# A change to a kernel

A Trainium2 kernel in raw Bass. Each change is traced through the code before it is run; then its result is given, and at the end why.

## The inputs

From the reference program:

~~~python
D_MODEL = 1024
BATCH = 1
SEQ = 512
DEPTH = 2
DEC_BATCH = 1
DEC_SEQ = 64
PAST_LEN = 256
CHUNK = 64
N_A = DEPTH // 2
N_B = DEPTH - N_A
A_HEADS = 16
Q_LORA = 384
KV_LORA = 256
NOPE_DIM = 64
ROPE_DIM = 32
V_DIM = 64
QK_DIM = NOPE_DIM + ROPE_DIM
ROPE_THETA = 10000.0
Q_BLOCK = 128
B_HEADS = 16
B_HEAD_DIM = D_MODEL // B_HEADS
LEFT_CHUNKS = 8
B_WINDOW = LEFT_CHUNKS * CHUNK
REL_CLIP = 128
P_HEADS = 8
N_KEYS = 128
N_EXPERTS = N_KEYS * N_KEYS
P_DKEY = 128
P_HALF = P_DKEY // 2
P_TOPK = 16
PEER_BLOCK = 128
NEG = -1e30
kernel_name = "yoco_mla_band_peer_stream_step"
_drawn_inputs = setup_inputs
def setup_inputs(seed: int = 0) -> dict:
    key = jax.random.key(seed)
    ks = iter(jax.random.split(key, 48))
    def nrm(shape, scale):
        return jax.random.normal(next(ks), shape, jnp.float32) * scale
    def gain(shape):
        return 1.0 + nrm(shape, 0.05)
    D = D_MODEL
    b_cache = min(B_WINDOW, PAST_LEN)
    return {
        "x_prompt": nrm((BATCH, SEQ, D), 1.0),
        "x_sample": nrm((DEC_BATCH, DEC_SEQ, D), 1.0),
        "c_prompt": nrm((BATCH, D), 1.0),
        "c_sample": nrm((DEC_BATCH, D), 1.0),
        "cache_a_ckv": nrm((N_A, DEC_BATCH, PAST_LEN, KV_LORA), 1.0),
        "cache_a_krope": nrm((N_A, DEC_BATCH, PAST_LEN, ROPE_DIM), 1.0),
        "cache_b_k": nrm((DEC_BATCH, b_cache, B_HEADS, B_HEAD_DIM), 1.0),
        "cache_b_v": nrm((DEC_BATCH, b_cache, B_HEADS, B_HEAD_DIM), 1.0),
        "ada_w": nrm((DEPTH, D, 6 * D), 0.5 * D ** -0.5),
        "ada_b": nrm((DEPTH, 6 * D), 0.02),
        "norm_mix_w": gain((DEPTH, D)),
        "norm_ffn_w": gain((DEPTH, D)),
        "a_w_in": nrm((N_A, D, Q_LORA + KV_LORA + ROPE_DIM), D ** -0.5),
        "a_q_lora_norm": gain((N_A, Q_LORA)),
        "a_kv_lora_norm": gain((N_A, KV_LORA)),
        "a_w_uq": nrm((N_A, Q_LORA, A_HEADS * QK_DIM), Q_LORA ** -0.5),
        "a_w_ukv": nrm((N_A, KV_LORA, A_HEADS * (NOPE_DIM + V_DIM)), KV_LORA ** -0.5),
        "a_q_norm": gain((N_A, QK_DIM)),
        "a_k_norm": gain((N_A, QK_DIM)),
        "a_w_o": nrm((N_A, A_HEADS * V_DIM, D), (A_HEADS * V_DIM) ** -0.5),
        "kv_ada_w": nrm((D, 2 * D), 0.5 * D ** -0.5),
        "kv_ada_b": nrm((2 * D,), 0.02),
        "kv_norm_w": gain((D,)),
        "b_w_kv": nrm((D, 2 * B_HEADS * B_HEAD_DIM), D ** -0.5),
        "b_k_norm": gain((B_HEAD_DIM,)),
        "b_w_q": nrm((N_B, D, B_HEADS * B_HEAD_DIM), D ** -0.5),
        "b_q_norm": gain((N_B, B_HEAD_DIM)),
        "b_rel_bias": nrm((N_B, B_HEADS, 2 * REL_CLIP + 1), 0.5),
        "b_w_o": nrm((N_B, B_HEADS * B_HEAD_DIM, D), (B_HEADS * B_HEAD_DIM) ** -0.5),
        "p_w_q": nrm((DEPTH, D, P_HEADS * P_DKEY), D ** -0.5),
        "p_subkeys": nrm((DEPTH, P_HEADS, 2, N_KEYS, P_HALF), P_HALF ** -0.5),
        "p_u": nrm((DEPTH, N_EXPERTS, D), D ** -0.5),
        "p_v": nrm((DEPTH, N_EXPERTS, D), P_HEADS ** -0.5),
    }
def setup_inputs(seed=0):
    import zlib
    import numpy as np
    out = dict(_drawn_inputs(seed))
    spreads = {}
    factors = {'cache_a_krope': 3.75,
     'norm_ffn_w': 2.802,
     'a_q_lora_norm': 8.0,
     'a_q_norm': 8.0,
     'a_k_norm': 8.0,
     'b_q_norm': 8.0,
     'b_rel_bias': 2.943}
    for name, (base, spread) in spreads.items():
        noise = np.random.default_rng([zlib.crc32(name.encode()), seed]).standard_normal(out[name].shape)
        drawn = base * np.exp(spread * noise) if base else spread * noise
        out[name] = __import__('jax').numpy.asarray(drawn.astype(out[name].dtype))
    for name, factor in factors.items():
        out[name] = (out[name] * factor).astype(out[name].dtype)
    return out
~~~

## The kernel

This version passes the check below. Parts that the changes do not touch are left out, as marked.

~~~python
from contextlib import ExitStack
import numpy as np
import concourse.bass as bass
from concourse import mybir
F32 = mybir.dt.float32
U32 = mybir.dt.uint32
ALU = mybir.AluOpType
ACT = mybir.ActivationFunctionType
AX = mybir.AxisListType
D = 1024
C = D // 128
SEQ = 512
DEC = 64
PAST = 256
CHUNK = 64
HEADS = 16
Q_LORA = 384
KV_LORA = 256
NOPE = 64
ROPE = 32
HALF = ROPE // 2
QK = NOPE + ROPE
# ... lines 23 to 26 left out
PH = 8
NKEYS = 128
TOPK = 16
# ... lines 30 to 33 left out
TILES = 5
PT = SEQ // 128
ROWS = [128] * PT + [DEC]
# ... lines 37 to 40 left out
V_SLOTS = 8
STRIDE = 32
WINDOW = 64
EXPERTS = PH * TOPK
COLS = [EXPERTS] * PT + [EXPERTS // 2]
FIRST = 4
STRIP = 512
ORDER = [PT] + list(range(PT))
# ... lines 49 to 51 left out
def build(nc, a, o):
    ctx = ExitStack()
    with ctx:
# ... lines 55 to 57 left out
        def sem(name):
            if name not in sem_names:
                sem_names[name] = ctx.enter_context(nc.semaphore(name))
            return sem_names[name]
        X = sb("X", TILES * D)
        G = sb("G", 2 * D)
        A = sb("A", 43936)
# ... lines 65 to 88 left out
        ringA = [A[:, 22560 + 1792 * b:24352 + 1792 * b] for b in range(2)]
        ringB = [A[:, 22560 + 1152 * b:23712 + 1152 * b] for b in range(2)]
        strips = [A[:, 24864 + STRIP * b:24864 + STRIP * (b + 1)] for b in range(2)]
# ... lines 92 to 103 left out
        cand, rest = temps[:, 0:256], temps[:, D:D + 256]
# ... lines 105 to 113 left out
        soft = A[:, 42272:42400]
# ... lines 115 to 163 left out
        qA_dram = scratch("qA_scratch", TILES, HEADS, QK, 128)
        kA_dram = [scratch("kAp_scratch", HEADS, QK, SEQ), scratch("kAs_scratch", HEADS, QK, PAST + DEC)]
        vA_dram = [scratch("vAp_scratch", C, 128, PT, 128), scratch("vAs_scratch", C, 128, 3, 128)]
        qB_dram = scratch("qB_scratch", TILES, C, 128, 128)
        kB_dram = [scratch("kBp_scratch", C, 128, SEQ), scratch("kBs_scratch", C, 128, DEC)]
        vB_dram = [scratch("vBp_scratch", C, 128, PT, 128), scratch("vBs_scratch", C, DEC, 128)]
        def unit(layer, k):
            return layer * TILES + k
        def u_at(u):
# ... lines 173 to 188 stand in the diff
            n = keys_of(t)
# ... lines 190 to 197 left out
        def pull(side, n=1):
            for _ in range(n):
                next(side, None)
        block = ctx.enter_context(nc.Block())
        @block.sync
        def _(sp):
            def load(dst, src, name, **kw):
                sp.dma_start(dst, src, **kw).then_inc(sem(name), 16)
# ... lines 206 to 209 left out
            with sp.Fori(0, ADA_BLOCKS // 4) as r:
                for b in range(4):
                    sp.wait_ge(sem("ada_freed"), r * 4 + b + 1)
                    sp.dma_start(ada_w[b], a["ada_w"][bass.ds(r * 4 + b, 1), :, :].rearrange("a p (c n) -> (a p) c n", c=C)).then_inc(sem(f"ada_w{b}_loaded"), 16)
# ... lines 214 to 222 left out
            sp.wait_ge(sem("ada_freed"), ADA_BLOCKS + 2)
            load(w_in, a["w_in"].rearrange("(p c) n -> p c n", c=C), "w_in_loaded")
            sp.wait_ge(sem("ada_freed"), ADA_BLOCKS + 4)
# ... lines 226 to 228 left out
            sp.wait_ge(sem("mods_summed"), ADA_BLOCKS + 4)
            load(mod_dram.rearrange("s j n -> s (j n)"), ada_bias, "mods_stored")
            sp.wait_ge(sem("mods_stored"), 16)
# ... lines 232 to 235 left out
            def store_keys_A(kind, k):
# ... lines 237 to 239 left out
                sp.wait_ge(sem("v_copied"), n + 1)
                load(vA_dram[s][:, 0:r, b, :].rearrange("g p n -> p g n"), Vst[0:r, :].rearrange("p (g n) -> p g n", g=C), "vA_stored")
                sp.wait_ge(sem("keysT_copied"), n + 1)
                load(kA_dram[s][:, :, 128 * b:128 * b + r].rearrange("h p n -> p h n"), KTst[0:QK, :, 0:r], "kA_stored")
            for k in range(2):
                if k == 1:
                    sp.wait_ge(sem("keys_normed"), 1)
                    sp.wait_ge(sem("keys_multiplied"), 1)
# ... lines 248 to 250 left out
            for i, t in enumerate(ORDER):
                r = ROWS[t]
                sp.wait_ge(sem("latents_normed"), i + 1)
                ckv, kr = (o["ckv_p"][rows_of(t), :], o["kr_p"][rows_of(t), :]) if t < PT else (o["ckv_s"], o["kr_s"])
# ... lines 255 to 257 left out
                sp.wait_ge(sem("qT_copied"), i + 1)
                load(qA_dram[t, :, :, 0:r].rearrange("h p n -> p h n"), qT[0:QK, :, 0:r], "qA_stored")
# ... lines 260 to 301 stand in the diff
                if layer == 0:
                    sp.wait_ge(sem("vA_stored"), 16 * len(KEYS_A))
                    sp.wait_ge(sem("kA_stored"), 16 * len(KEYS_A))
# ... lines 305 to 320 stand in the diff
                    break
                sp.wait_ge(sem("mixed"), TILES)
                gate_row(G_mix, "mix1", 1, "mix_gate_loaded")
                load(rows_r[:, 0:2 * BD], a["bqk"].partition_broadcast(128), "bqk_loaded")
                sp.wait_ge(sem("pq_multiplied"), 2 * TILES)
                load(w_k, a["w_kv"][:, 0:D].rearrange("(p c) n -> p c n", c=C), "w_k_loaded")
                sp.wait_ge(sem("experts_added"), TILES)
# ... lines 328 to 332 left out
                for i, t in enumerate(ORDER):
                    r = ROWS[t]
                    dk, dv = (o["bk_p"][rows_of(t), :], o["bv_p"][rows_of(t), :]) if t < PT else (o["bk_s"][PAST - DEC:, :], o["bv_s"][PAST - DEC:, :])
                    sp.wait_ge(sem("bk_normed"), i + 1)
                    load(dk, kn_b[0:r, :], "bk_stored")
                    sp.wait_ge(sem("bv_copied"), i + 1)
# ... lines 339 to 341 left out
                    sp.wait_ge(sem("bkT_copied"), i + 1)
                    load(kB_dram[0][:, :, rows_of(t)].rearrange("g p n -> p g n") if t < PT else kB_dram[1].rearrange("g p n -> p g n"),
                         kTst[:, :, 0:r], "kB_stored")
                    sp.wait_ge(sem("bqT_copied"), i + 1)
                    load(qB_dram[t, :, :, 0:r].rearrange("g p n -> p g n"), qTst[:, :, 0:r], "qB_stored")
                sp.wait_ge(sem("bq_turned"), TILES)
                for name in ("bk_stored", "bv_stored", "vB_stored", "kB_stored", "qB_stored"):
                    sp.wait_ge(sem(name), 16 * TILES)
            for k, t in enumerate(ORDER):
                sp.wait_ge(sem("experts_added"), unit(1, k) + 1)
                load(o["y_p"][rows_of(t), :] if t < PT else o["y_s"], xt[t][0:ROWS[t], :], "y_stored")
            sp.wait_ge(sem("y_stored"), 16 * TILES)
            sp.wait_ge(sem("kept_past_stored"), 32)
        @block.tensor
        def _(pe):
# ... lines 357 to 370 left out
            with pe.Fori(0, ADA_BLOCKS // 4) as g:
                for b in range(4):
                    pe.wait_ge(sem("mods_summed"), g * 4 + b + 1)
                    pe.wait_ge(sem(f"ada_w{b}_loaded"), (g + 1) * 16)
# ... lines 375 to 402 left out
            for i, t in enumerate(ORDER):
# ... lines 404 to 426 left out
                for h in range(HEADS):
                    ins = pe.transpose(P[0:QK, h // 4, (h % 4) * 128:(h % 4) * 128 + r], qn[0:r, h, :], ident[0:r, 0:r])
# ... lines 429 to 431 left out
            def attention(layer, k):
                t, u = ORDER[k], unit(layer, k)
# ... lines 434 to 444 stand in the diff
                            ring = ringA[pair % 2][0:QK, :]
                            lhs = ring[:, 1536 + 128 * (i % 2):1536 + 128 * (i % 2) + r]
                            rhs = ring[:, 512 * (i % 2):512 * (i % 2) + nk]
                        else:
                            ring = ringB[pair % 2][64 * (i % 2):64 * (i % 2) + 64, :]
                            lhs, rhs = ring[:, 1024:1024 + r], ring[:, 0:nk]
                        masked = layer == 0 and t < PT
                        ins = pe.matmul(P[0:r, n % 2, 0:nk], lhs, rhs, start=True, stop=not masked, skip_group_check=True)
                        if masked:
# ... lines 454 to 461 stand in the diff
                        for b, size in enumerate(bl):
# ... lines 463 to 471 stand in the diff
                        V = (ringA[pair % 2][:, 1024:1536] if layer == 0 else ringB[pair % 2][:, 512:1024]).rearrange("p (b n) -> p b n", n=128)
                        p0 = 64 * (h % 2)
                        for b, size in enumerate(bl):
# ... lines 475 to 483 stand in the diff
            def out_chunk(layer, k, c):
                t, u = ORDER[k], unit(layer, k)
                r, pair = ROWS[t], C * u + c
# ... lines 487 to 493 stand in the diff
                ins.then_inc(sem("out_chunks"), 1)
            def select(layer, k):
                t, u = ORDER[k], unit(layer, k)
                turn_norm(f"ffn{layer}", t)
                pe.wait_ge(sem("hT_ready"), norm_at[f"ffn{layer}", t] + 1)
                for c in range(C):
                    ins = pe.transpose(P[:, 2 + c // 4, (c % 4) * 128:(c % 4) * 128 + 128], hT[:, c, :], ident[:, :])
# ... lines 501 to 506 stand in the diff
                    ins.then_inc(sem("pq_multiplied"), 1)
                    yield
                pe.wait_ge(sem("pq_copied"), u + 1)
                pe.wait_ge(sem("h_row_ready"), u + 1)
                for c in range(C):
                    ins = pe.transpose(P[:, c // 4, (c % 4) * 128:(c % 4) * 128 + 128], qsb[:, c * 128:(c + 1) * 128], ident[:, :])
                ins.then_inc(sem("pq_turned"), 1)
                yield
                pe.wait_ge(sem("pqT_copied"), u + 1)
                pe.wait_ge(sem("skT_loaded"), 16 * (layer + 1))
                for g in range(2 * PH):
                    h, half = g // 2, g % 2
                    ins = pe.matmul(P[:, 2 + 2 * (h // 4) + half, (h % 4) * 128:(h % 4) * 128 + 128],
                                    qTp[64 * half:64 * half + 64, h, :], skT[64 * half:64 * half + 64, h, :], start=True, stop=True,
                                    skip_group_check=True)
                ins.then_inc(sem("key_scores_ready"), 1)
                yield
# ... lines 524 to 529 stand in the diff
                    for i in range(2):
# ... lines 531 to 533 left out
            def turn_weights(layer, k):
                t, u = ORDER[k], unit(layer, k)
                pe.wait_ge(sem("weights_ready"), u + 1)
                if t < PT:
                    ins = pe.transpose(P[:, 3, 0:128], weight[:, 0:128], ident[:, :])
                else:
                    for i in range(2):
# ... lines 541 to 583 stand in the diff
                r = ROWS[t]
# ... lines 585 to 610 left out
                ins.then_inc(sem("bq_turned"), 1)
# ... lines 612 to 619 stand in the diff
            step = Chain(act, "act_steps")
            row_sum = stat[:, 32:48]
            def squares(kind, t):
                r, k = ROWS[t], ORDER.index(t)
# ... lines 624 to 627 left out
                done, count = {"mix0": ("mixed", 0), "ffn0": ("mixed", k + 1), "mid": ("experts_added", k + 1), "ffn1": ("mixed", TILES + k + 1)}[kind]
# ... lines 629 to 633 left out
            act.activation(cT[:, 2 * C:4 * C], cT[:, 0:2 * C], ACT.Exp, scale=-1.0).then_inc(sem("c_exp"), 1)
            act.wait_ge(sem("eps_ready"), 1)
            def keys_A(kind, k):
# ... lines 637 to 648 left out
                act.activation(stat[0:r, 48:64], stat[0:r, 32:48], ACT.Sqrt, scale=1.0 / QK, bias=eps[0:r, :]).then_inc(sem("keys_rms"), 1)
# ... lines 650 to 653 left out
            for i, t in enumerate(ORDER):
# ... lines 655 to 673 left out
                act.activation(stat[0:r, 80:96], stat[0:r, 64:80], ACT.Sqrt, scale=1.0 / QK, bias=eps[0:r, :]).then_inc(sem("q_rms"), 1)
                act.wait_ge(sem("q_turned"), i + 1)
                for b in range(4):
                    ins = act.copy(qT[0:QK, 4 * b:4 * b + 4, 0:r], P[0:QK, b, :].rearrange("p (c n) -> p c n", c=4)[:, :, 0:r])
                ins.then_inc(sem("qT_copied"), 1)
# ... lines 679 to 685 stand in the diff
                        if n >= 2:
                            act.wait_ge(sem("probs_turned"), n - 1)
# ... lines 688 to 695 stand in the diff
                        full = sum(size == 128 for size in bl)
                        src = P[:, 2, :].rearrange("p (b n) -> p b n", n=128)
                        ins = act.copy(probT[m % 2][:, 0:full, 0:r], src[:, 0:full, 0:r])
# ... lines 699 to 706 stand in the diff
                            act.wait_ge(sem("out_chunks"), C * u)
                        act.copy(oT[:, c, 0:r], P[:, 3, 0:r]).then_inc(sem("heads_copied"), 1)
                    yield
            def select(layer, k):
                t, u = ORDER[k], unit(layer, k)
                squares(f"ffn{layer}", t)
                act.wait_ge(sem("h_turned_back"), u + 1)
                for b in range(2):
# ... lines 715 to 721 stand in the diff
                    act.wait_ge(sem("pq_multiplied"), 2 * u + b + 1)
                    ins = act.copy(qsb[:, 512 * b:512 * b + 512], P[:, 4 + b, :])
                ins.then_inc(sem("pq_copied"), 1)
                act.wait_ge(sem("pq_turned"), u + 1)
                act.wait_ge(sem("out_chunks"), C * (u + 1))
                for b in range(2):
                    ins = act.copy(qTp[:, 4 * b:4 * b + 4, :], P[:, b, :].rearrange("p (c n) -> p c n", c=4))
                ins.then_inc(sem("pqT_copied"), 1)
                act.wait_ge(sem("key_scores_ready"), u + 1)
# ... lines 731 to 742 stand in the diff
                act.wait_ge(sem("dots_done"), u_at(u) + n)
# ... lines 744 to 761 stand in the diff
                r = ROWS[t]
# ... lines 763 to 786 left out
                for b in range(2):
# ... lines 788 to 795 stand in the diff
            step = Chain(dve, "dve_steps")
# ... lines 797 to 799 left out
            def divide(kind, t):
                r, i = ROWS[t], norm_at[kind, t]
# ... lines 802 to 879 left out
            for i, t in enumerate(ORDER):
# ... lines 881 to 894 left out
                dve.tensor_reduce(stat[0:r, 64:80], qT_r[0:r, 0:HEADS * QK].rearrange("p (h e) -> p h e", h=HEADS), AX.X, ALU.add).then_inc(sem("q_squares_summed"), 1)
# ... lines 896 to 903 left out
                rotate(qn, r, t if t < PT else 2).then_inc(sem("q_normed"), 1)
                dve.wait_ge(sem("q_normed"), i + 1)
                copy_keys_A("new", t)
            def attention(layer, k):
                t, u = ORDER[k], unit(layer, k)
                r, nk = ROWS[t], keys_of(t)
                for i in range(HEADS + 1):
                    n = u * HEADS + i
                    if i:
                        m = n - 1
                        dve.wait_ge(sem("probs_ready"), m + 1)
                        if m >= 2:
                            dve.wait_ge(sem("probs_turned"), m - 1)
                        step(dve.reciprocal(stat[0:r, 18:19], row_sum[0:r, i - 1:i]))
                        dve.tensor_scalar(turner[m % 2][0:r, 0:r], ident[0:r, 0:r], stat[0:r, 18:19], None, ALU.mult)\
                           .then_inc(sem("turner_ready"), 1)
                    if i < HEADS:
                        dve.wait_ge(sem("scores_ready"), n + 1)
                        peak = stat[0:r, 16 + n % 2:17 + n % 2]
                        if layer == 0:
                            if n >= 2:
                                dve.wait_ge(sem("probs_ready"), n - 1)
                            dve.tensor_reduce(peak, P[0:r, n % 2, 0:nk], AX.X, ALU.max, negate=True).then_inc(sem("max_ready"), 1)
                        else:
                            m = n - TILES * HEADS
                            off = STRIP - nk if t < PT else 128
                            dve.wait_ge(sem("probs_turned"), n - 1)
                            dve.wait_ge(sem(f"strip{m % 2}_loaded"), 16 * (m // 2 + 1))
                            dve.tensor_tensor_reduce(probs[n % 2][0:r, 0:nk], P[0:r, n % 2, 0:nk], strips[m % 2][0:r, off:off + nk], -1.0, -LOWEST,
                                                     ALU.add, ALU.min, peak).then_inc(sem("max_ready"), 1)
                    yield
                dve.wait_ge(sem("out_chunks"), C * (u + 1))
                dve.wait_ge(sem("mix_gate_loaded"), 16 * (MIX_GATES[u] + 1))
                step(dve.tensor_tensor(xn[0:r, :].rearrange("p (b n) -> p b n", b=2), P[0:r, 4:6, :],
                                       G_mix[0:r, :].rearrange("p (b n) -> p b n", b=2), ALU.mult))
                dve.tensor_tensor(xt[t][0:r, :], xt[t][0:r, :], xn[0:r, :], ALU.add).then_inc(sem("mixed"), 1)
                dve.wait_ge(sem("mixed"), u + 1)
                yield
# ... lines 942 to 957 left out
            def decode(layer, k, group):
# ... lines 959 to 961 left out
                sf = soft[:, at].rearrange("p (h k) -> p h k", h=n)
                dve.tensor_tensor(sf, best[:, lo:hi, :], bc(best[:, lo:hi, 0:1], [128, n, TOPK]), ALU.subtract).then_inc(sem("best_shifted"), 1)
# ... lines 964 to 990 left out
                mine = slice(lo * TOPK // every, hi * TOPK // every)
                dve.tensor_scalar(expert[u % 2][:, mine], chosen[:, mine], 2.0, None, ALU.mult).then_inc(sem("experts_chosen"), 1)
                dve.wait_ge(sem("best_exp"), 2 * u + group + 1)
                step(dve.tensor_reduce(stat[:, 24:24 + n], sf, AX.X, ALU.add))
                step(dve.reciprocal(stat[:, 24:24 + n], stat[:, 24:24 + n]))
                for p, e, off, every in parts:
                    ins = dve.tensor_tensor(gate[u % 2][p:e, lo * TOPK // every:hi * TOPK // every].rearrange("p (h k) -> p h k", h=n),
                                            soft[p:e, at].rearrange("p (h k) -> p h k", h=n)[:, :, off:TOPK:every],
# ... lines 999 to 1006 stand in the diff
                turned(kind, t)
                ins = modulate(kind, t, hT)
                if t == PT:
                    step(ins)
# ... lines 1011 to 1017 stand in the diff
                    yield from decode(layer, k, group)
            def dot(layer, k, j):
                u = unit(layer, k)
# ... lines 1021 to 1025 left out
            def list_rows(layer, k):
# ... lines 1027 to 1034 left out
                ins.then_inc(sem("expertsT_ready"), 1)
            def weigh(layer, k):
                t, u = ORDER[k], unit(layer, k)
# ... lines 1038 to 1040 left out
            def spread_weights(layer, k):
                t, u = ORDER[k], unit(layer, k)
                dve.wait_ge(sem("weights_turned"), u + 1)
# ... lines 1044 to 1050 stand in the diff
                        spread_piece(layer, k, piece)
                else:
                    for i in range(2):
                        at = slice(64 * i, 64 * i + 64)
                        ins = dve.tensor_copy(spread_at[at, :, 31].rearrange("p (m j) -> p m j", j=2), P[at, 2 + i, 0:64].rearrange("p (j m) -> p m j", m=STRIDE))
                    ins.then_inc(sem("weights_spread"), 4)
# ... lines 1057 to 1081 stand in the diff
                            list_rows(layer, k)
                        elif j == 1 and k:
                            weigh(layer, k - 1)
                        elif j == 3:
# ... lines 1086 to 1088 left out
                                add_experts(layer, k - 2)
                        elif k >= 2 and j == 46:
# ... lines 1091 to 1099 stand in the diff
                add_experts(layer, TILES - 2)
# ... lines 1101 to 1108 stand in the diff
                sums, rms = stat[0:r, columns:columns + 16], stat[0:r, columns + 16:columns + 32]
# ... lines 1110 to 1146 left out
                ins.then_inc(sem("bkT_copied"), 1)
# ... lines 1148 to 1155 stand in the diff
            def gather_u(layer, k, j):
                u = unit(layer, k)
# ... lines 1158 to 1163 left out
            def gather_v(layer, k, i):
                t, u = ORDER[k], unit(layer, k)
                js = ROWS[t] // STRIDE
# ... lines 1167 to 1173 stand in the diff
            for layer in range(2):
                pool.wait_ge(sem("q_turned" if layer == 0 else "bq_turned"), TILES)
                pool.memset(spread, 0.0).then_inc(sem("spread_zeroed"), 1)
                for k in range(TILES + 1):
                    us = COLS[ORDER[k]] if k < TILES else 0
                    vs = ROWS[ORDER[k - 1]] if k else 0
                    for j in range(max(us, vs)):
                        for i in range(us * j // max(us, vs), us * (j + 1) // max(us, vs)):
                            if i in (0, us // 2):
                                pool.wait_ge(sem("experts_chosen"), 2 * unit(layer, k) + (1 if i == 0 else 2))
                            gather_u(layer, k, i)
                        for i in range(vs * j // max(us, vs), vs * (j + 1) // max(us, vs)):
                            if i == 0:
                                pool.wait_ge(sem("expertsT_ready"), unit(layer, k - 1) + 1)
# ... lines 1188 to 1192 left out
def kernel(x_prompt, x_sample, c_prompt, c_sample, cache_a_ckv, cache_a_krope, cache_b_k, cache_b_v,
# ... lines 1194 to 1212 left out
    strips = np.stack([ext[:, 127 - q:127 - q + STRIP] for q in range(128)], axis=1)
# ... lines 1214 to 1243 left out
~~~

## The check

Each version is built for the chip and then run in the instruction-level simulator with its race detector on. The run must end, and the outputs must be finite and agree with the reference within bounds. A version can fail by a data race, a semaphore race, a deadlock, NaN or inf, wrong values, a read of memory that it has not written, or a refusal by the build. The simulator fills memory that was never written with NaN and refuses most reads of bytes that still belong to an earlier tile.

## Change 1, to the kernel above

~~~diff
--- before.py
+++ after.py
@@ -173,16 +173,12 @@
             return sum(COLS[ORDER[i % TILES]] for i in range(u))
         def v_at(u):
             return sum(ROWS[ORDER[i % TILES]] for i in range(u))
-        def groups_before(at):
-            u = 0
-            while v_at(u + 1) <= at:
-                u += 1
-            return STRIDE * u + (at - v_at(u)) // (ROWS[ORDER[u % TILES]] // STRIDE)
-        def loads_of(pair):
-            layer, t = pair // C // TILES, ORDER[pair // C % TILES]
-            return (3 if t < PT else 4) if layer == 0 else (3 if t < PT else 5)
-        def loaded(pair):
-            return 16 * sum(loads_of(p) for p in range(pair % 2, pair + 1, 2))
+        def groups_at(u):
+            return v_at(u) // 2
+        def keys_loaded(pair):
+            return 16 * sum(3 if p // C == 5 and ORDER[0] == PT else 2 for p in range(pair % 2, pair + 1, 2))
+        def values_loaded(pair):
+            return 16 * sum(1 if ORDER[p // C % TILES] < PT else 2 for p in range(pair % 2, pair + 1, 2))
         def keys_of(t):
             return 128 * (t + 1) if t < PT else PAST + DEC
         def blocks_of(t):
@@ -260,42 +256,65 @@
             def attention(layer, k):
                 t, u = ORDER[k], unit(layer, k)
                 r, nk, s = ROWS[t], keys_of(t), seq_of(t)
-                for g in range(C):
+                def keys(g):
                     pair = C * u + g
                     if pair >= 2:
-                        sp.wait_ge(sem("values_summed"), 2 * (pair - 1))
-                    name = f"pair{pair % 2}_loaded"
+                        sp.wait_ge(sem("scores_ready"), 2 * (pair - 1))
+                    name = f"keys{pair % 2}_loaded"
                     if layer == 0:
                         ring = ringA[pair % 2]
                         load(ring[0:QK, 0:1024].rearrange("p (h n) -> p h n", h=2)[:, :, 0:nk],
                              kA_dram[s][2 * g:2 * g + 2, :, 0:nk].rearrange("h p n -> p h n"), name)
-                        V = ring[:, 1024:1536].rearrange("p (b n) -> p b n", n=128)
+                        load(ring[0:QK, 1536:1792].rearrange("p (h n) -> p h n", h=2)[:, :, 0:r],
+                             qA_dram[t, 2 * g:2 * g + 2, :, 0:r].rearrange("h p n -> p h n"), name)
+                        return
+                    ring = ringB[pair % 2]
+                    load(ring[:, 1024:1024 + r], qB_dram[t, g, :, 0:r], name)
+                    if t < PT:
+                        load(ring[:, 0:nk], kB_dram[0][g, :, 0:nk], name)
+                    else:
+                        load(ring[:, 0:PAST], a["past_kT"][128 * g:128 * g + 128, :], name)
+                        load(ring[:, PAST:PAST + DEC], kB_dram[1][g, :, :], name)
+                def values(g):
+                    pair = C * u + g
+                    if pair >= 2:
+                        sp.wait_ge(sem("values_summed"), 2 * (pair - 1))
+                    name = f"values{pair % 2}_loaded"
+                    V = (ringA[pair % 2][:, 1024:1536] if layer == 0 else ringB[pair % 2][:, 512:1024]).rearrange("p (b n) -> p b n", n=128)
+                    if layer == 0:
                         full = nk // 128
                         load(V[:, 0:full, :], vA_dram[s][g, :, 0:full, :], name)
                         if nk % 128:
                             load(V[0:DEC, full, :], vA_dram[s][g, 0:DEC, full, :], name)
-                        load(ring[0:QK, 1536:1792].rearrange("p (h n) -> p h n", h=2)[:, :, 0:r],
-                             qA_dram[t, 2 * g:2 * g + 2, :, 0:r].rearrange("h p n -> p h n"), name)
+                    elif t < PT:
+                        load(V[:, 0:t + 1, :], vB_dram[0][g, :, 0:t + 1, :], name)
                     else:
-                        ring = ringB[pair % 2]
-                        V = ring[:, 512:1024].rearrange("p (b n) -> p b n", n=128)
-                        if t < PT:
-                            load(ring[:, 0:nk], kB_dram[0][g, :, 0:nk], name)
-                            load(V[:, 0:t + 1, :], vB_dram[0][g, :, 0:t + 1, :], name)
-                        else:
-                            load(ring[:, 0:PAST], a["past_kT"][128 * g:128 * g + 128, :], name)
-                            load(ring[:, PAST:PAST + DEC], kB_dram[1][g, :, :], name)
-                            load(V[:, 0:2, :], a["past_v"].rearrange("(b p) n -> p b n", p=128)[:, :, 128 * g:128 * g + 128], name)
-                            load(V[0:DEC, 2, :], vB_dram[1][g, :, :], name)
-                        load(ring[:, 1024:1024 + r], qB_dram[t, g, :, 0:r], name)
-                        for h in (2 * g, 2 * g + 1):
-                            m = k * HEADS + h
-                            if m >= 2:
-                                sp.wait_ge(sem("max_ready"), TILES * HEADS + m - 1)
-                            load(strips[m % 2], a["bias_strips"][h], f"strip{m % 2}_loaded")
+                        load(V[:, 0:2, :], a["past_v"].rearrange("(b p) n -> p b n", p=128)[:, :, 128 * g:128 * g + 128], name)
+                        load(V[0:DEC, 2, :], vB_dram[1][g, :, :], name)
+                def biases(g):
+                    for h in (2 * g, 2 * g + 1):
+                        m = k * HEADS + h
+                        if m >= 2:
+                            sp.wait_ge(sem("max_ready"), TILES * HEADS + m - 1)
+                        load(strips[m % 2], a["bias_strips"][h], f"strip{m % 2}_loaded")
+                def out_rows(g):
+                    pair = C * u + g
                     if pair >= 2:
                         sp.wait_ge(sem("out_chunks"), pair - 1)
                     load(w_o[pair % 2], a["w_oA" if layer == 0 else "w_oB"][128 * g:128 * g + 128, :], f"w_o{pair % 2}_loaded")
+                keys(0)
+                if layer == 1:
+                    biases(0)
+                keys(1)
+                values(0)
+                for g in range(C):
+                    if g + 2 < C:
+                        keys(g + 2)
+                    if g + 1 < C:
+                        if layer == 1:
+                            biases(g + 1)
+                        values(g + 1)
+                    out_rows(g)
             def gate_row(dst, kind, s, name):
                 load(dst, mod_dram[s, GATE[kind], :].partition_broadcast(128), name)
             for layer in range(2):
@@ -305,16 +324,16 @@
                     sp.wait_ge(sem("qA_stored"), 16 * TILES)
                     sp.wait_ge(sem("lat_stored"), 32 * TILES)
                     sp.wait_ge(sem("q_turned"), TILES)
-                attention(layer, 0)
                 load(w_pq, a["p_w_q"][layer].rearrange("(p c) n -> p c n", c=C), "w_pq_loaded")
                 load(skT, a["skT"][layer], "skT_loaded")
+                attention(layer, 0)
                 if layer == 0:
                     gate_row(G_ffn, "ffn0", 1, "ffn_gate_loaded")
                 sp.wait_ge(sem("mixed"), unit(layer, 0) + 1)
                 gate_row(G_mix, f"mix{layer}", 0, "mix_gate_loaded")
                 for k in range(1, TILES):
                     attention(layer, k)
-                    if k == 3:
+                    if k == 4:
                         sp.wait_ge(sem("experts_added"), unit(layer, 0) + 1)
                         gate_row(G_ffn, f"ffn{layer}", 0, "ffn_gate_loaded")
                 if layer == 1:
@@ -434,11 +453,11 @@
                 r, nk, bl = ROWS[t], keys_of(t), blocks_of(t)
                 if u:
                     pe.wait_ge(sem("scores_copied"), u)
-                for i in range(HEADS + 2):
+                for i in range(HEADS + 3):
                     n = u * HEADS + i
                     if i < HEADS:
                         pair = n // 2
-                        pe.wait_ge(sem(f"pair{pair % 2}_loaded"), loaded(pair))
+                        pe.wait_ge(sem(f"keys{pair % 2}_loaded"), keys_loaded(pair))
                         if n >= 2:
                             pe.wait_ge(sem("probs_ready"), n - 1)
                         if layer == 0:
@@ -454,8 +473,8 @@
                             ins = pe.matmul(P[0:r, n % 2, nk - CHUNK:nk], masks[:, 0:128], masks[:, 128:128 + CHUNK],
                                             start=False, stop=True, skip_group_check=True)
                         ins.then_inc(sem("scores_ready"), 1)
-                    if 1 <= i <= HEADS:
-                        m = n - 1
+                    if 2 <= i < HEADS + 2:
+                        m = n - 2
                         pe.wait_ge(sem("turner_ready"), m + 1)
                         if m:
                             pe.wait_ge(sem("probs_copied"), m)
@@ -463,9 +482,11 @@
                             ins = pe.matmul(P[0:size, 2, b * 128:b * 128 + r], probs[m % 2][0:r, b * 128:b * 128 + size],
                                             turner[m % 2][0:r, 0:r], start=True, stop=True, skip_group_check=True)
                         ins.then_inc(sem("probs_turned"), 1)
-                    if i >= 2:
-                        m, h = n - 2, i - 2
+                    if i >= 3:
+                        m, h = n - 3, i - 3
                         pair = m // 2
+                        if h % 2 == 0:
+                            pe.wait_ge(sem(f"values{pair % 2}_loaded"), values_loaded(pair))
                         pe.wait_ge(sem("probs_copied"), m + 1)
                         if pair and h % 2 == 0:
                             pe.wait_ge(sem("heads_copied"), pair)
@@ -475,9 +496,8 @@
                             ins = pe.matmul(P[p0:p0 + 64, 3, 0:r], V[0:size, b, p0:p0 + 64], probT[m % 2][0:size, b, 0:r],
                                             start=(b == 0), stop=(b == len(bl) - 1), skip_group_check=True)
                         ins.then_inc(sem("values_summed"), 1)
-                    if i >= 4 and i % 2 == 0:
-                        c = (i - 4) // 2
-                        out_chunk(layer, k, c)
+                    if i >= 5 and i % 2 == 1:
+                        out_chunk(layer, k, (i - 5) // 2)
                     yield
                 out_chunk(layer, k, C - 1)
                 yield
@@ -487,7 +507,7 @@
                 pe.wait_ge(sem("heads_copied"), pair + 1)
                 pe.wait_ge(sem(f"w_o{pair % 2}_loaded"), 16 * (pair // 2 + 1))
                 if u and c == 0:
-                    pe.wait_ge(sem("expertsT_ready"), u)
+                    pe.wait_ge(sem("expertsT_ready"), u - 1 if k else u)
                 for b in range(2):
                     ins = pe.matmul(P[0:r, 4 + b, :], oT[:, c, 0:r], w_o[pair % 2][:, 512 * b:512 * b + 512],
                                     start=(c == 0), stop=(c == C - 1), skip_group_check=True)
@@ -501,6 +521,8 @@
                 ins.then_inc(sem("h_turned_back"), 1)
                 yield
                 pe.wait_ge(sem("w_pq_loaded"), 16 * (layer + 1))
+                if u:
+                    pe.wait_ge(sem("expertsT_ready"), u)
                 for b in range(2):
                     for c in range(C):
                         ins = pe.matmul(P[:, 4 + b, :], hT[:, c, :], w_pq[:, c, 512 * b:512 * b + 512], start=(c == 0), stop=(c == C - 1))
@@ -524,6 +546,7 @@
             def turn_experts(layer, k):
                 t, u = ORDER[k], unit(layer, k)
                 pe.wait_ge(sem("experts_chosen"), 2 * u + 2)
+                pe.wait_ge(sem("mixed"), min(u + 2, TILES * (layer + 1)))
                 if t < PT:
                     ins = pe.transpose(P[:, 4, 0:128], chosen[:, 0:128], ident[:, :])
                 else:
@@ -541,43 +564,53 @@
                         at = slice(64 * i, 64 * i + 64)
                         ins = pe.matmul(P[at, 2 + i, 0:64], weight[at, 0:64], ident[at, at], start=True, stop=True, skip_group_check=True)
                 ins.then_inc(sem("weights_turned"), 1)
-            def add_values(layer, k, m):
+            def add_values(layer, k, g):
                 t, u = ORDER[k], unit(layer, k)
                 js = ROWS[t] // STRIDE
-                if m % 8 == 0:
-                    pe.wait_ge(sem("weights_spread"), 4 * u + m // 8 + 1)
-                for j in range(js):
+                m, j0 = 2 * g // js, 2 * g % js
+                if g % 16 == 0:
+                    pe.wait_ge(sem("weights_spread"), 4 * u + g // 16 + 1)
+                for j in (j0, j0 + 1):
                     at = v_at(u) + m * js + j
                     pe.wait_ge(sem(f"v{at % V_SLOTS}_gathered"), 16 * (at // V_SLOTS + 1))
                 for b in range(2):
-                    for j in range(js):
+                    for j in (j0, j0 + 1):
                         at = v_at(u) + m * js + j
                         w = STRIDE * ((m * js + j) % WINDOW) + STRIDE - 1 - m
                         ins = pe.matmul(Y[32 * j:32 * j + 32, b, :], spread[:, w:w + STRIDE], v_slot[at % V_SLOTS][:, 512 * b:512 * b + 512],
                                         start=(m == 0), stop=(m == STRIDE - 1), skip_group_check=True)
                 ins.then_inc(sem("values_added"), 1)
             def side(layer, k):
-                if k < TILES:
-                    yield from attention(layer, k)
-                    yield from select(layer, k)
+                if k + 1 < TILES:
+                    yield from select(layer, k + 1)
+                if k + 2 < TILES:
+                    yield from attention(layer, k + 2)
             def experts(layer):
+                for _ in attention(layer, 0):
+                    pass
+                for _ in select(layer, 0):
+                    pass
+                for _ in attention(layer, 1):
+                    pass
                 turn_experts(layer, 0)
                 for k in range(TILES + 1):
-                    rest = side(layer, k + 1)
+                    rest = side(layer, k)
                     if k:
-                        u = unit(layer, k - 1)
+                        u, groups = unit(layer, k - 1), ROWS[ORDER[k - 1]] // 2
                         turn_weights(layer, k - 1)
                         if u:
                             pe.wait_ge(sem("experts_added"), u)
-                        for m in range(STRIDE):
-                            add_values(layer, k - 1, m)
-                            pull(rest, 2)
+                        for g in range(groups):
+                            add_values(layer, k - 1, g)
+                            e = EXPERTS * (g + 1) // groups
+                            if e <= 16:
+                                pull(rest, EXPERTS // groups // 2)
+                            elif e >= 24 and e % 4 == 0:
+                                pull(rest)
                     for _ in rest:
                         pass
                     if k + 1 < TILES:
                         turn_experts(layer, k + 1)
-            for _ in side(0, 0):
-                pass
             experts(0)
             turn_norm("mid", ORDER[0])
             for i, t in enumerate(ORDER):
@@ -612,8 +645,6 @@
             pe.wait_ge(sem("bkT_copied"), TILES)
             pe.wait_ge(sem("bqT_copied"), TILES)
             pe.wait_ge(sem("bv_copied"), TILES)
-            for _ in side(1, 0):
-                pass
             experts(1)
         @block.scalar
         def _(act):
@@ -679,7 +710,7 @@
             def attention(layer, k):
                 t, u = ORDER[k], unit(layer, k)
                 r, nk, bl = ROWS[t], keys_of(t), blocks_of(t)
-                for i in range(HEADS + 2):
+                for i in range(HEADS + 4):
                     n = u * HEADS + i
                     if i < HEADS:
                         act.wait_ge(sem("max_ready"), n + 1)
@@ -688,8 +719,8 @@
                         src, sign = (P[0:r, n % 2, 0:nk], 1.0) if layer == 0 else (probs[n % 2][0:r, 0:nk], -1.0)
                         act.activation(probs[n % 2][0:r, 0:nk], src, ACT.Exp, scale=sign, bias=stat[0:r, 16 + n % 2:17 + n % 2],
                                        accum_out=row_sum[0:r, i:i + 1]).then_inc(sem("probs_ready"), 1)
-                    if 1 <= i <= HEADS:
-                        m = n - 1
+                    if 2 <= i < HEADS + 2:
+                        m = n - 2
                         act.wait_ge(sem("probs_turned"), m + 1)
                         if m >= 2:
                             act.wait_ge(sem("values_summed"), m - 1)
@@ -699,8 +730,8 @@
                         if full < len(bl):
                             ins = act.copy(probT[m % 2][0:bl[-1], full, 0:r], src[0:bl[-1], full, 0:r])
                         ins.then_inc(sem("probs_copied"), 1)
-                    if i >= 3 and i % 2 == 1:
-                        c = (i - 3) // 2
+                    if i >= 5 and i % 2 == 1:
+                        c = (i - 5) // 2
                         act.wait_ge(sem("values_summed"), u * HEADS + 2 * c + 2)
                         if c == 0 and u:
                             act.wait_ge(sem("key_scores_ready"), u)
@@ -715,7 +746,6 @@
                     ins = act.copy(hrow[u % 2].rearrange("n (p c) -> n c p", c=C)[:, 4 * b:4 * b + 4, :],
                                    P[:, 2 + b, :].rearrange("n (c p) -> n c p", c=4))
                 ins.then_inc(sem("h_row_ready"), 1)
-                yield
                 if u:
                     act.wait_ge(sem("experts_chosen"), 2 * u)
                 for b in range(2):
@@ -731,12 +761,11 @@
                 for b in range(4):
                     ins = act.copy(scores_r[:, 512 * b:512 * b + 512], P[:, 2 + b, :])
                 ins.then_inc(sem("scores_copied"), 1)
-                yield
-                for group in range(2):
-                    act.wait_ge(sem("best_shifted"), 2 * u + group + 1)
-                    sf = soft[:, 0:FIRST * TOPK] if group == 0 else soft[:, FIRST * TOPK:]
-                    act.activation(sf, sf, ACT.Exp).then_inc(sem("best_exp"), 1)
-                    yield
+            def choose_exp(layer, k, group):
+                u = unit(layer, k)
+                act.wait_ge(sem("best_shifted"), 2 * u + group + 1)
+                sf = soft[:, 0:FIRST * TOPK] if group == 0 else soft[:, FIRST * TOPK:]
+                act.activation(sf, sf, ACT.Exp).then_inc(sem("best_exp"), 1)
             def weigh(layer, k):
                 t, u = ORDER[k], unit(layer, k)
                 n = COLS[t]
@@ -744,18 +773,25 @@
                 if u:
                     act.wait_ge(sem("weights_spread"), 4 * u)
                 act.activation(active[:, 0:n], dots[u % 2][:, 0:n], ACT.Gelu_apprx_tanh).then_inc(sem("gelu_ready"), 1)
-            def side(layer, k):
-                if k < TILES:
-                    yield from attention(layer, k)
-                    yield from select(layer, k)
+            def choose_beside(layer, k, first, second):
+                rest = attention(layer, k + 1) if k + 1 < TILES else iter(())
+                pull(rest, first)
+                choose_exp(layer, k, 0)
+                pull(rest, second - first)
+                choose_exp(layer, k, 1)
+                for _ in rest:
+                    pass
             def experts(layer):
+                for _ in attention(layer, 0):
+                    pass
+                select(layer, 0)
+                choose_beside(layer, 0, 8, HEADS + 4)
                 for k in range(TILES + 1):
                     if k:
                         weigh(layer, k - 1)
-                    for _ in side(layer, k + 1):
-                        pass
-            for _ in side(0, 0):
-                pass
+                    if k + 1 < TILES:
+                        select(layer, k + 1)
+                        choose_beside(layer, k + 1, *((8, HEADS + 4) if k else (4, 10)))
             experts(0)
             squares("mid", ORDER[0])
             for i, t in enumerate(ORDER):
@@ -788,8 +824,6 @@
                     ins = act.copy(qTst[:, 4 * b:4 * b + 4, 0:r], P[:, 2 + b, :].rearrange("p (c n) -> p c n", c=4)[:, :, 0:r])
                 ins.then_inc(sem("bqT_copied"), 1)
             act.wait_ge(sem("qB_stored"), 16 * TILES)
-            for _ in side(1, 0):
-                pass
             experts(1)
         @block.vector
         def _(dve):
@@ -999,8 +1033,8 @@
                                             bc(stat[p:e, 24:24 + n].unsqueeze(2), [e - p, n, TOPK // every]), ALU.mult)
                 step(ins)
                 yield
-            def select(layer, k):
-                t, u = ORDER[k], unit(layer, k)
+            def prepare(layer, k):
+                t = ORDER[k]
                 kind = f"ffn{layer}"
                 divide(kind, t)
                 yield
@@ -1011,7 +1045,8 @@
                     ins = dve.tensor_copy(hT[:, :, DEC:2 * DEC], hT[:, :, 0:DEC])
                 ins.then_inc(sem("hT_ready"), 1)
                 yield
-                dve.wait_ge(sem("scores_copied"), u + 1)
+            def choose(layer, k):
+                dve.wait_ge(sem("scores_copied"), unit(layer, k) + 1)
                 for group in range(2):
                     for h in range(4 * group, 4 * group + 4):
                         yield from choose_head(h)
@@ -1044,7 +1079,7 @@
                 if k == 0:
                     dve.wait_ge(sem("spread_zeroed"), layer + 1)
                 if u:
-                    dve.wait_ge(sem("values_added"), STRIDE * u)
+                    dve.wait_ge(sem("values_added"), groups_at(u))
                 if t < PT:
                     step(dve.tensor_copy(weightT, P[:, 3, 0:128]))
                     for piece in range(2):
@@ -1057,25 +1092,37 @@
             def spread_piece(layer, k, piece):
                 u = unit(layer, k)
                 if piece >= 2:
-                    dve.wait_ge(sem("values_added"), STRIDE * u + 8 * (piece - 1))
+                    dve.wait_ge(sem("values_added"), groups_at(u) + 16 * (piece - 1))
                 half = piece % 2
                 dve.tensor_copy(spread_at[:, 32 * half:32 * half + 32, 31].rearrange("p (m j) -> p m j", j=4),
                                 weightT.rearrange("p (j m) -> p m j", m=STRIDE)[:, 8 * piece:8 * piece + 8, :]).then_inc(sem("weights_spread"), 1)
             def add_experts(layer, k):
                 t, u = ORDER[k], unit(layer, k)
                 r = ROWS[t]
-                dve.wait_ge(sem("values_added"), STRIDE * (u + 1))
+                dve.wait_ge(sem("values_added"), groups_at(u + 1))
                 dve.wait_ge(sem("ffn_gate_loaded"), 16 * (MIX_GATES[u] + 1))
                 step(dve.tensor_tensor(hot[0:r, :].rearrange("p (b n) -> p b n", b=2), Y[0:r, :, :],
                                        G_ffn[0:r, :].rearrange("p (b n) -> p b n", b=2), ALU.mult))
                 dve.tensor_tensor(xt[t][0:r, :], xt[t][0:r, :], hot[0:r, :], ALU.add).then_inc(sem("experts_added"), 1)
-            def side(layer, k):
-                if k < TILES:
-                    yield from attention(layer, k)
-                    yield from select(layer, k)
             def experts(layer):
+                for _ in attention(layer, 0):
+                    pass
+                for _ in prepare(layer, 0):
+                    pass
+                picks, heads = choose(layer, 0), attention(layer, 1)
+                pull(heads, 2)
+                for _ in range(16):
+                    pull(picks, 2)
+                    pull(heads)
+                for _ in picks:
+                    pass
+                for _ in heads:
+                    pass
                 for k in range(TILES):
-                    t, rest = ORDER[k], side(layer, k + 1)
+                    t = ORDER[k]
+                    ready = prepare(layer, k + 1) if k + 1 < TILES else iter(())
+                    picks = choose(layer, k + 1) if k + 1 < TILES else iter(())
+                    heads = attention(layer, k + 2) if k + 2 < TILES else iter(())
                     for j in range(COLS[t]):
                         dot(layer, k, j)
                         if j == 0:
@@ -1091,9 +1138,21 @@
                             spread_piece(layer, k - 1, 2)
                         elif k >= 2 and j == 78:
                             spread_piece(layer, k - 1, 3)
-                        if j >= 6 and j % 2 == 0:
-                            pull(rest)
-                    for _ in rest:
+                        if j in (5, 8):
+                            pull(ready)
+                        if k == 0:
+                            if j >= 24:
+                                pull(picks)
+                                if j % 3 == 0:
+                                    pull(heads)
+                        elif j >= 24:
+                            if j % 8 in (0, 3, 6):
+                                pull(picks)
+                            if j >= 28 and j % 4 == 0:
+                                pull(heads)
+                    for _ in picks:
+                        pass
+                    for _ in heads:
                         pass
                 weigh(layer, TILES - 1)
                 spread_weights(layer, TILES - 1)
@@ -1101,8 +1160,6 @@
                 for piece in (2, 3):
                     spread_piece(layer, TILES - 1, piece)
                 add_experts(layer, TILES - 1)
-            for _ in side(0, 0):
-                pass
             experts(0)
             dve.wait_ge(sem("experts_added"), TILES)
             def head_norm(r, i, name, banks, squared, columns, dst, w):
@@ -1148,8 +1205,6 @@
             dve.wait_ge(sem("bk_stored"), 16 * TILES)
             dve.wait_ge(sem("kB_stored"), 16 * TILES)
             dve.wait_ge(sem("bq_turned"), TILES)
-            for _ in side(1, 0):
-                pass
             experts(1)
         @block.gpsimd
         def _(pool):
@@ -1167,7 +1222,7 @@
                 at = v_at(u) + i
                 n = STRIDE * (i % js) + i // js
                 if at >= V_SLOTS:
-                    pool.wait_ge(sem("values_added"), groups_before(at - V_SLOTS) + 1)
+                    pool.wait_ge(sem("values_added"), (at - V_SLOTS) // 2 + 1)
                 table = a[f"uv{layer}"].rearrange("e (x n) -> (e x) n", x=2)
                 pool.indirect_dma_start(v_slot[at % V_SLOTS], None, table,
                                         bass.IndirectOffsetOnAxis(ap=expertT[u % 3][:, n:n + 1], axis=0)).then_inc(sem(f"v{at % V_SLOTS}_gathered"), 16)
~~~

### Trace

1. Hunks in diff order.
 - Helpers: `groups_at`, `keys_loaded` and `values_loaded` replace `groups_before` and `loaded`.
 - SP attention: the pair load splits into keys, values, biases and out_rows, on semaphores `keys0/1_loaded` and `values0/1_loaded`.
 - SP order: `w_pq` and `skT` load before attention 0, and the G_ffn reload moves to k == 4.
 - PE attention: the turn lags by 2, values by 3, out chunk by 5; 19 trips.
 - PE waits: `out_chunk` on `expertsT_ready`, `select` on `expertsT_ready`, `turn_experts` on `mixed`.
 - `add_values` covers two rows per group; `side` runs select(k+1) then attention(k+2).
 - ACT: lags, 20 trips, `choose_exp` and `choose_beside`.
 - DVE: `select` splits into `prepare` and `choose`; group counts change; pulls are rescheduled.
 - Pool: the `v_slot` free count changes.

2. Do the load counts match? Layer 0 keys are two loads (K, Q). Layer 1 keys are two, or three for the sample tile, which is unit 5: `3 if p // C == 5`. Values are one load for t < PT. For the sample tile, nk = 320 gives full = 2 plus a 64-row tail, two loads, and layer 1 also two. Pair 0: keys 32, values 32. Pair 8 on side 0: four sample pairs give keys 128, plus 32 is 160. Pair 40 adds 48. Counts agree.

3. Can a key load overwrite a ring still being read? `keys` waits `scores_ready >= 2 * (pair - 1)`: pair 2 waits for 2, so both heads of pair 0 have used K and Q. V lies at 1024:1536 in ringA and 512:1024 in ringB, apart from K and Q, and waits `values_summed`. PE waited for the full earlier count before those increments, so two loads in flight never make up one count. In layer 1 the rings sit over the old ones, but `bq_turned` and the stores were waited for first. Ordered.

4. Can SP block itself? At trip g: `keys(g+2)` needs scores of head 2g+1; keys(g) and biases(g) were issued earlier. `values(g+1)` needs the value sum of head 2g-1, on PE trip 2g+2, which needs keys(g+1), values(g-1) and, on the trip before, w_o(g-2). All were issued. `out_rows(g)` needs chunk g-2, on PE trip 2g+1, which needs nothing SP has not issued. No cycle.

5. Attention lags, i = 5. PE scores 5 (wait `probs_ready` 4), turns m = 3 (`turner_ready` 4, `probs_copied` 3), sums head 2 (`probs_copied` 3, `heads_copied` 1), then does chunk 0. ACT at i = 5 does probs 5, copies m = 3, then the heads of c = 0 after `values_summed` 2. Heads 0 and 1 were summed at PE trips 3 and 4, so `heads_copied` 1 arrives. Does ACT need anything PE has yet to issue? `max_ready` 6 needs scores 5, issued; `probs_turned` 4 is issued before the sum. The last trips: PE i = 18 sums head 15, ACT i = 19 copies c = 7, then the final chunk. The probs slot is reused after `probs_turned` n-1, probT after `values_summed` m-1, and bank 2 after `probs_copied` m. Every hand-off has its wait.

6. PSUM banks 4 and 5 under the new order. Attention(k+1) writes them and DVE reads them up to `mixed`; `turn_experts(k)` writes bank 4 after `mixed >= u + 2`, capped at the layer end. DVE's listing raises `expertsT_ready`, and select(k+1) waits for u before its pq products. Attention(k+2) then waits `scores_copied` for key scores in 2 to 5. `out_chunk` waits u-1 (u at k = 0): for k = 1 in layer 0 that is 0, as experts(0) have not yet been turned. The PSUM page makes same-bank access by two engines an error, so these waits matter, and they hold.

7. Bank 3: `turn_weights(k-1)` writes it, then select(k+1) writes 2 and 3. Select is pulled only after the first `add_values`, which waits `weights_spread` 4u+1, raised after DVE copied bank 3. Closed by that wait.

8. Groups. Sample tile: js = 2, m = g, 32 groups. Others: js = 4, m = g//2, j0 = 0 or 2, 64 groups. `groups_at(1)` = 32, `groups_at(2)` = 96. Piece 2 replaces m 0..7, 16 groups: `groups_at(u) + 16 * (piece - 1)` is right. Pool: row `at` frees when group `(at - 8) // 2` is done, count +1: right, as tile starts are even. `start=(m == 0)` clears each quadrant j separately, as the PSUM page has it by bank and quadrant.

9. Interleaving of PE and DVE. Select has five yields, so eight early pulls reach attention trip 2. DVE `spread_piece` 2 at j = 46 waits 16 groups. PE before the 16th group has pulled 10 times, to attention trip 4, needing the turner of head 2, DVE trip 3. DVE pulled heads at 28, 32, 36, 40, 44, trips 0..4. At j = 78, 32 groups: PE reaches trip 12, needing DVE trip 11; DVE has done 0..12. Pool's value rows run with j, and PE's needs stay behind. No cycle.

10. Does `choose_exp` hold ACT against DVE? For k >= 1, ACT stops after trip 7 until `best_shifted`. DVE trip 9 at j = 64 needs probs 8, so the shift must be issued within 16 picks. `best_exp` in turn must be waited for only after DVE trip 7, at j = 56, the 13th pick. For k = 0 (4, 10): trip 5 at j = 39, again 16 picks; group 1's exp wait must come after the 28th pick (j = 51, before that trip's heads). The opening loop also gives 16 picks by trip 9. The yields in `choose_head` and most of `decode` are left out. Three bounds of 16 suggest constants fitted to those yields, but this stays unproven.

11. Buffers newly beside each other: choose(k+1) with attention(k+2). stat 16..18 and 32..47 against 24..27: apart. oT waits `key_scores_ready`, so qTp is read first. hrow slot u%2: `weigh(k-1)` on ACT waits all dots of tile k-1 before select(k+1) writes. xn is written after the out chunks, which follow the norm turn on PE. The addresses of probs, turner and temps are left out.

12. `w_pq` and `skT` early: before layer 0 SP has waited for the A stores and `q_turned`; for layer 1 for `bq_turned` and, through the mid stage, `pq_multiplied` 10 and `experts_added` 5. G_ffn at k == 4 waits `experts_added` of tile 0, made at DVE k = 2, j = 3; its next reader is at k = 3, j = 3. SP has issued attention(4) by then. Closed.

13. Weighing: every printed access has its wait. The riskiest new access is `turn_experts` into bank 4 after attention(k+1), closed by `pe.wait_ge(sem("mixed"), min(u + 2, TILES * (layer + 1)))`. The remaining doubt is a deadlock from the unseen yields of step 10, or an unseen alias. The forecast is a pass.

Verdict before the run: it passes the check (chance of passing: 75 in 100).

### Result

The version deadlocked.

~~~text
DeadlockException: Deadlock detected!
simulate(): machine quiescent with 24 timeline(s) still parked — deadlock:
  core 0 I-12744: parked on SemWait { wait: SyncWait { sync_type: semaphore, id: 227, ant_name: Some("u1_gathered"), wait_mode: sem_ge_imm, wait_value: Some(880), wait_reg: None }, receive_overhead_ns: 7 }
  core 0 I-19220: parked on SemWait { wait: SyncWait { sync_type: semaphore, id: 192, ant_name: Some("values_added"), wait_mode: sem_ge_imm, wait_value: Some(41), wait_reg: None }, receive_overhead_ns: 8 }
  core 0 I-3025: parked on SemWait { wait: SyncWait { sync_type: semaphore, id: 172, ant_name: Some("probs_ready"), wait_mode: sem_ge_imm, wait_value: Some(65), wait_reg: None }, receive_overhead_ns: 29 }
[cut]
~~~

## Trying a fix

Step 9 missed this cycle. The probable owners are Pool at `values_added` 41, `v_slot` row 88, row 24 of unit 1; DVE at `u1_gathered` 880, likely dot 25 of unit 2 with four slots; and PE at `probs_ready` 65, trip 2 of attention 4. The list is cut. Eight pulls under `if e <= 16:` cover five select yields and trips 0 to 2, so PE waits for head 0 before group 8. DVE starts that head at j = 28; Pool cannot pass row 24 without group 8. After a pull at e, DVE reaches only j = e + 8. Odd PE trip i from 5 to 15 waits through `heads_copied` for ACT trip i, thus DVE trip i at 28 + 4i. It therefore needs e >= 20 + 4i. Six early pulls supply that for every trip.

~~~diff
--- before.py
+++ after.py
@@ -604,5 +604,5 @@
                             add_values(layer, k - 1, g)
                             e = EXPERTS * (g + 1) // groups
-                            if e <= 16:
+                            if e <= 12:
                                 pull(rest, EXPERTS // groups // 2)
                             elif e >= 24 and e % 4 == 0:
~~~

Trip 0 now ends the early pulls, and trip i comes at e = 20 + 4i. Trip 2 needs j = 32 with 36 reachable; trip 5 needs 48 with 48 reachable; trip 9 needs 64 with 64. The opposite direction holds: DVE's `out_chunks` wait at j = 96 needs group 47, whose rows end at 95. Odd trips have no spare row, and unseen yields in `choose_head` and `decode`, or a hidden alias, remain the risk. Chance of passing: 82 in 100.

The patched version passed the check.

The run confirms that the shorter early region ends the deadlock; it tried no other hunk alone, and the patched version was not run on a chip. The patch cures the wait cycle. It gives up two early attention pulls, also for k = 1, where the printed lines form no such cycle. "Odd trips have no spare row" holds for 5 to 15 only: trip 3 needs j = 36, with 40 reachable. An earlier DVE start than `if j >= 28` is another place, untested.

## Why change 1 failed

PE runs the attention in one program with the value groups that free `v_slot` rows. A pull may therefore wait only for DVE work that Pool can still feed before the next group. In `gather_v`, group g frees the slots for rows 2g + 8 and 2g + 9 of a 64-group tile, and Pool's loop issues u and v rows one for one there.

Before the change DVE pulled attention from j = 6 on every second j, while PE made two pulls per four rows. The two sides stayed close enough for the ring.

The wait cycle is in the program, so a chip would hang too (not run); the Trainium skill's page on debugging hangs lists unsatisfiable waits.

The trace in hindsight. Step 9 went wrong. It counted correctly that "eight early pulls reach attention trip 2", then closed with "Pool's value rows run with j, and PE's needs stay behind", without testing Pool's wait. It tested only j = 46 and j = 78, after the early region. Testing each pull against the ring would also have shown that trips 3 to 17 came too soon.

The k = 1 pass escapes: with 64 value rows against 128 u rows, i = 16 blocks only at j = 33, after DVE's pulls at 28 and 32.

Steps 10 and 13 placed the remaining doubt in yields inside `choose_head` and `decode`, or in an unseen alias; this cycle does not depend on them, and the patched version passed with those lines as they were. The counts of steps 2 and 8 hold.

To carry over. When one engine's side work is paced by pulls between steps that free ring slots, count its yields. At each pull, check how far the gathering engine's free-slot wait lets the partner engine go, including tiles where the two gathers run at equal rate.
